# A change to a kernel

A Trainium2 kernel in Tile. Each change is traced through the code before it is run; then its result is given, and at the end why.

## The inputs

From the reference program:

~~~python
D_MODEL = 2048
BATCH = 1
SEQ = 256
DEPTH = 2
HEAD_DIM = 128
ATTN_WIDTH = D_MODEL // 2
N_Q_HEADS = ATTN_WIDTH // HEAD_DIM
N_KV_HEADS = max(1, N_Q_HEADS // 4)
GQA_GROUP = N_Q_HEADS // N_KV_HEADS
KV_WIDTH = N_KV_HEADS * HEAD_DIM
WINDOW = 128
BLOCK = 128
GMLP_WIDTH = D_MODEL - ATTN_WIDTH
GMLP_HEAD_DIM = 128
N_GMLP_HEADS = GMLP_WIDTH // GMLP_HEAD_DIM
CHUNK = 128
IN_WIDTH = ATTN_WIDTH + 2 * KV_WIDTH + 2 * GMLP_WIDTH
D_FF = 5632
CONV_WIDTH = 3
ROPE_THETA = 10000.0
EPS = 1e-6
MASK_VALUE = -1e30
DEPTH_2 = 1
CTX_LEN = 256
GRID_W = 64
N_MOD = 6
D_MIX = D_MODEL
HY_W = D_MIX // 2
HY_GROUPS = 8
HY_ORDER = 2
HY_PROJ = (HY_ORDER + 1) * HY_W
HY_CONV = 3
HY_POS_EMB = 33
HY_FILT_H = 64
HY_TARGET = 1e-2
HY_FAST = 0.3
HY_SLOW = 1.5
SSD_W = D_MIX - HY_W
SSD_HEADDIM = 64
SSD_HEADS = SSD_W // SSD_HEADDIM
SSD_GROUPS = 2
SSD_HPG = SSD_HEADS // SSD_GROUPS
SSD_STATE = 128
SSD_CONV = 3
SSD_CHUNK = 128
SSD_XBC = SSD_W + 2 * SSD_GROUPS * SSD_STATE
def setup_inputs(seed=0):
    out = dict(first_inputs(seed))
    for name, value in second_inputs(seed + 1).items():
        if name != "x":
            out[name + "_2"] = value
    return out
def setup_inputs(seed=0):
    import zlib
    import numpy as np
    out = dict(_drawn_inputs(seed))
    spreads = {}
    factors = {'norm1_g': 3.058,
     'q_norm_g': 8.0,
     'k_norm_g': 8.0,
     'sink': 8.0,
     'sgu_ln_g': 8.0,
     'sgu_ln_b': 8.0,
     'b_s': 7.067,
     'attn_out_g': 5.664,
     'sgu_out_g': 5.943,
     'norm2_g': 5.311,
     'conv_b': 8.0,
     'ctx_2': 6.403,
     'c_ctx_2': 8.0,
     'norm1_w_2': 11.172,
     'hy_conv_b_2': 37.171,
     'filt_freq_2': 2.672,
     'hy_norm_w_2': 56.856,
     'ssd_conv_b_2': 64.0,
     'ssd_d_2': 64.0,
     'ssd_norm_w_2': 56.0,
     'norm2_w_2': 11.215}
    for name, (base, spread) in spreads.items():
        noise = np.random.default_rng([zlib.crc32(name.encode()), seed]).standard_normal(out[name].shape)
        drawn = base * np.exp(spread * noise) if base else spread * noise
        out[name] = jnp.asarray(drawn.astype(out[name].dtype))
    for name, factor in factors.items():
        out[name] = (out[name] * factor).astype(out[name].dtype)
    return out
~~~

## The kernel

This version passes the check below. Parts that the changes do not touch are left out, as marked.

~~~python
import math
from contextlib import ExitStack
import numpy as np
import concourse.bass as bass
import concourse.tile as tile
from concourse import mybir
F32 = mybir.dt.float32
F32R = mybir.dt.float32r
ALU = mybir.AluOpType
AF = mybir.ActivationFunctionType
AX = mybir.AxisListType
PSUM = bass.MemoryType.PSUM
P = 128
T = 256
D = 2048
KT = D // P
NH = 8
FF_T = 44
EPS = 1e-6
UNIT = 16
HALF = 8
MAGIC = 12582912.0
TWO_PI = (6.28125, 0.0019350051879882812, 3.0199159819e-07)
PI_LO = 3.1415925
RAW_BUFS = 3
HI_BUFS = 5
LO_BUFS = 4
HI_AHEAD = 4
LO_AHEAD = 3
MM_BUFS = 5
WO_FIRST = 8
LEAD_IN = (4, 2)
LEAD_O = 3
LEAD_UP = 2
LEAD_DOWN = 2
DOWN_MERGED = True
ADA_UP = 0.17
ADA_DOWN = 0.5
FFN_PIECES = [(0, 15), (15, 30), (30, 44)]
def tiles(w, ks, ms):
    K, M = w.shape
    v = w.reshape(K // P, P, M // P, P)
    return v[ks, :, ms, :]
def order_a(m_list, k_list):
    ks = [k for m in m_list for k in k_list]
    ms = [m for m in m_list for k in k_list]
    return ks, ms
def order_b(m_list, k_list):
    ks = [k for k in k_list for m in m_list]
    ms = [m for k in k_list for m in m_list]
    return ks, ms
def order_m(m_list, k_list, first):
    a, b = order_b(m_list[:first], k_list)
    c, d = order_a(m_list[first:], k_list)
    return a + c, b + d
# ... lines 56 to 84 left out
def units_of(a, ks, ms):
    t = tiles(a, np.array(ks), np.array(ms))
    return t.reshape(-1, UNIT, P, P).transpose(0, 2, 1, 3).reshape(-1, P, UNIT * P)
def cols(v):
    v = np.asarray(v, np.float32).reshape(-1, P)
    return v.T
PV = {}
def _pv(name, n):
    PV[name] = (PV["_n"], n)
    PV["_n"] += n
PV["_n"] = 0
for _l in range(2):
    for _n, _c in (
# ... lines 98 to 108 left out
def host(inp):
# ... lines 110 to 125 left out
    out["ctxT"] = np.ascontiguousarray(f["ctx_2"][0].T.reshape(KT, P, T).transpose(1, 0, 2))
    pv = np.zeros((P, PV["_n"]), np.float32)
    def put(name, v):
        o, n = PV[name]
        pv[:, o:o + n] = cols(v)
    for l in range(2):
        for n in ("norm1_g", "norm2_g", "attn_out_g", "sgu_out_g", "q_norm_g", "k_norm_g", "sgu_ln_g", "sgu_ln_b", "conv_b"):
# ... lines 133 to 148 left out
    put("ssd_d", np.repeat(f["ssd_d_2"][0], 64))
    out["pv"] = pv
    bc = lambda v: np.ascontiguousarray(np.broadcast_to(np.asarray(v, np.float32).reshape(1, -1), (P, v.size)))
    out["sink"] = bc(f["sink"].reshape(-1))
    out["bs"] = np.stack([bc(f["b_s"][l]) for l in range(2)])
    out["wsT"] = np.ascontiguousarray(f["w_s"].transpose(0, 3, 1, 2)).reshape(2, P, NH * P)
    out["cvec"] = np.stack([bc(f["c_2"][0]), bc(f["c_ctx_2"])])
    out["dtv"] = np.concatenate([bc(f["dt_bias_2"][0]), bc(f["a_log_2"][0])], axis=1)
# ... lines 157 to 166 left out
def constants():
# ... lines 168 to 173 left out
    s = np.sin(ang).T
    o["rope"] = np.concatenate([np.concatenate([c, c], 0), np.concatenate([s, -s], 0)], 1).astype(np.float32)
    i = np.arange(T)[:, None]
    j = np.arange(T)[None, :]
    m = np.where(np.abs(i - j) <= 128, 0.0, -1e30).astype(np.float32)
    o["mask"] = np.ascontiguousarray(m.reshape(2, P, T).transpose(1, 0, 2))
    o["ident"] = np.eye(P, dtype=np.float32)
    L = T
    w = 2 * np.pi * (np.arange(L) + 0.5) / (2 * L)
# ... lines 183 to 204 left out
def wait(n):
    for _ in range(n):
        yield
def late(n, g):
    yield from wait(n)
    yield from g
class Act:
    def __init__(self, t):
        self.t = t
        self.pend = set()
class Stream:
    def __init__(self, k, units):
        self.k = k
        self.units = units
        self.raw = {}
        self.his = {}
        self.dma_pos = 0
        self.hi_done = 0
        self.lo_done = 0
        self.cur = None
        self.cur_id = -1
        self.off = HALF
        self.halves = {}
        self.limit = 1 << 30
    def pump_dma(self, upto=1 << 30, after=None):
        nc = self.k.nc
        while self.dma_pos < min(self.units, self.lo_done // 2 + RAW_BUFS, upto):
            t = self.k.p_raw.tile([P, UNIT * P], F32, tag="raw", name="raw")
            w = self.k.i["wst"][self.dma_pos]
            if self.dma_pos == 0:
                h = HALF * P
                nc.sync.dma_start(out=t[:, :h], in_=w[:, :h])
                if after is not None:
                    after()
                nc.sync.dma_start(out=t[:, h:], in_=w[:, h:])
            else:
                nc.sync.dma_start(out=t, in_=w)
            self.raw[self.dma_pos] = t
            self.dma_pos += 1
    def emit_hi(self):
        u, half = divmod(self.hi_done, 2)
        if u >= self.units:
            return False
        self.pump_dma()
        sl = self.raw[u][:, half * HALF * P:(half + 1) * HALF * P]
        hi = self.k.p_hi.tile([P, HALF, P], F32R, tag="hi", name="hi")
        self.k.nc.scalar.copy(out=hi.rearrange("p a b -> p (a b)"), in_=sl)
        self.his[self.hi_done] = (hi, sl)
        self.hi_done += 1
        return True
    def emit_lo(self):
        if self.lo_done >= 2 * self.units:
            return False
        u, half = divmod(self.lo_done, 2)
        hi, sl = self.his.pop(self.lo_done)
        lo = self.k.p_lo.tile([P, HALF, P], F32R, tag="lo", name="lo")
# ... lines 261 to 266 left out
        if half == 1:
            self.raw.pop(u)
            self.pump_dma()
        return True
    def prefetch(self, cur):
        while self.hi_done < min(cur + HI_AHEAD, self.limit):
            if not self.emit_hi():
                break
        while self.lo_done < min(cur + LO_AHEAD, self.limit, self.hi_done):
            if not self.emit_lo():
                break
    def advance(self):
        self.halves.pop(self.cur_id, None)
        self.cur_id += 1
        self.prefetch(self.cur_id)
        self.cur = self.halves[self.cur_id]
        self.off = 0
    def tile(self, n=1):
        if self.off == HALF:
            self.advance()
        if self.off % 4 == 0:
            self.k.tick()
        o = self.off
        self.off += n
        hi, lo = self.cur
        return (
            hi[:, o:o + n].rearrange("p a b -> p (a b)"),
            lo[:, o:o + n].rearrange("p a b -> p (a b)"),
        )
class Prog:
    def __init__(self, tc, i, o, ctx):
        self.tc = tc
        self.nc = tc.nc
        self.i = i
        self.o = o
        self.ctx = ctx
        self.gens = []
        self.flags = set()
        self.rate = 0.0
    def pool(self, name, bufs=1, space=None, ctx=None):
        kw = {"space": space} if space is not None else {}
        return (ctx or self.ctx).enter_context(self.tc.tile_pool(name=name, bufs=bufs, **kw))
    def add(self, g):
        self.gens.append(g)
        return g
    def tick(self):
        for g in list(self.gens):
            try:
                next(g)
            except StopIteration:
                self.gens.remove(g)
    def drain(self, g=None):
        n = 0
        while self.gens if g is None else g in self.gens:
            self.tick()
            n += 1
            assert n < 10000
    def until(self, *names):
        while not all(n in self.flags for n in names):
            yield
    def need(self, act, k):
        n = 0
        while k in act.pend:
            self.tick()
            n += 1
            assert n < 10000, k
    def setup(self, units):
# ... lines 334 to 340 left out
        self.x = self.p_act.tile([P, KT, T], F32, name="x")
        self.u = [Act(self.p_act.tile([P, KT, 2, T], F32R, name=f"u{n}")) for n in range(2)]
        c = self.p_const
        self.pv = c.tile([P, PV["_n"]], F32, name="pv")
        self.ident = c.tile([P, P], F32, name="ident")
        self.ones = c.tile([P, P], F32, name="ones")
        self.eps = c.tile([P, 1], F32, name="eps")
        self.warm = c.tile([P, 1], F32, name="warm")
        self.acc = c.tile([P, T], F32, name="acc")
        self.vx = c.tile([P, T], F32, name="vx")
        self.rx = c.tile([P, T], F32, name="rx")
        self.vn = c.tile([P, 2], F32, name="vn")
        self.rn = c.tile([P, 2], F32, name="rn")
        self.mod = c.tile([P, 2, 96, 2], F32, name="mod")
        self.hdn = c.tile([64, T], F32, name="hdn")
        self.st = Stream(self, units)
    def col(self, name, j=0):
        o, n = PV[name]
        return self.pv[:, o + j:o + j + 1]
    def mmps(self):
        return self.p_mm.tile([P, 512], F32, tag="mm", name="mm")
    def aux(self):
        return self.p_aux.tile([P, 512], F32, tag="aux", name="aux")
    def mm3(self, d, hi, lo, act, k, first, last):
        nc = self.nc
        self.need(act, k)
        a = act.t[:, k]
        nc.tensor.matmul(d, lhsT=hi, rhs=a[:, 0], start=first, stop=False)
        nc.tensor.matmul(d, lhsT=hi, rhs=a[:, 1], start=False, stop=False)
        nc.tensor.matmul(d, lhsT=lo, rhs=a[:, 0], start=False, stop=last)
    def mm_a(self, ps, act, k, first, last, merged=False, dst=0):
        nc = self.nc
        hi, lo = self.st.tile()
        if merged:
            self.mm3(ps[:, dst * T:(dst + 1) * T], hi, lo, act, k, first, last)
            return
        self.need(act, k)
        a = act.t[:, k]
        nc.tensor.matmul(ps, lhsT=hi, rhs=a.rearrange("p a b -> p (a b)"), start=first, stop=False)
        nc.tensor.matmul(ps[:, T:2 * T], lhsT=lo, rhs=a[:, 0], start=False, stop=last)
    def mm_b(self, pss, act, k, n, first, last):
        nc = self.nc
        hi, lo = self.st.tile(n)
        self.need(act, k)
        for h in range(2):
            ps = pss[h][:, :n * P]
            ah = act.t[:, k, 0, h * P:(h + 1) * P]
            al = act.t[:, k, 1, h * P:(h + 1) * P]
            nc.tensor.matmul(ps, lhsT=ah, rhs=hi, start=first, stop=False)
            nc.tensor.matmul(ps, lhsT=ah, rhs=lo, start=False, stop=False)
            nc.tensor.matmul(ps, lhsT=al, rhs=hi, start=False, stop=last)
    def gemm_a(self, act, ks=range(KT), merged=False):
        return self.gemm_m(1, act, ks, merged)[0]
    def gemm_m(self, count, act, ks=range(KT), merged=False):
        pss = [self.mmps() for _ in range(count)]
        ks = list(ks)
        for n, k in enumerate(ks):
            for ps in pss:
                self.mm_a(ps, act, k, n == 0, n == len(ks) - 1, merged)
        return pss
    def put_hi(self, act, k, src, scale=None):
        nc = self.nc
        d = act.t[:, k, 0]
        if scale is None:
            nc.scalar.copy(out=d, in_=src)
        else:
            nc.scalar.activation(out=d, in_=src, func=AF.Copy, scale=scale)
    def put_lo(self, act, k, src, scale=None):
        nc = self.nc
        d = act.t[:, k]
        if scale is None:
            nc.vector.tensor_tensor(out=d[:, 1], in0=src, in1=d[:, 0].bitcast(F32), op=ALU.subtract)
        else:
            nc.vector.scalar_tensor_tensor(
                out=d[:, 1], in0=src, scalar=scale, in1=d[:, 0].bitcast(F32), op0=ALU.mult, op1=ALU.subtract
            )
        act.pend.discard(k)
    def sq(self, pool, src, first, acc):
        if first:
            self.nc.scalar.activation(out=acc, in_=src, func=AF.Square)
            return None
        s = pool.tile([P, T], F32, tag="sq", name="sq", bufs=2)
        self.nc.scalar.activation(out=s, in_=src, func=AF.Square)
        return s
    def sq_add(self, s, acc):
        if s is not None:
            self.nc.vector.tensor_tensor(out=acc, in0=acc, in1=s, op=ALU.add)
    def norm(self, name, r, acc, n, v=None, nat=None):
        nc = self.nc
        self.flags.discard(name)
        ps = self.aux()
        nc.tensor.matmul(ps[:, :T], lhsT=self.ones, rhs=acc, start=True, stop=True)
        w = T
        if nat is not None:
            for h in range(2):
                nc.tensor.matmul(
                    ps[:, T + h:T + h + 1], lhsT=acc[:, h * P:(h + 1) * P], rhs=self.ones[:, 0:1], start=True, stop=True
                )
        yield
        nc.scalar.activation(out=r, in_=ps[:, :T], func=AF.Sqrt, scale=1.0 / n, bias=self.eps)
        if nat is not None:
            rn, vn = nat
            nc.scalar.activation(out=rn, in_=ps[:, T:T + 2], func=AF.Sqrt, scale=1.0 / n, bias=self.eps)
            nc.vector.tensor_scalar(
                out=vn, in0=ps[:, T:T + 2], scalar1=1.0 / n, scalar2=EPS, op0=ALU.mult, op1=ALU.add
            )
        if v is not None:
            nc.vector.tensor_scalar(out=v, in0=ps[:, :T], scalar1=1.0 / n, scalar2=EPS, op0=ALU.mult, op1=ALU.add)
        yield
        nc.vector.reciprocal(out=r, in_=r)
        if nat is not None:
            nc.vector.reciprocal(out=rn, in_=rn)
        self.flags.add(name)
    def warm_sqrt(self):
        self.nc.scalar.activation(out=self.warm, in_=self.eps, func=AF.Sqrt)
    def load_x(self):
        nc = self.nc
        nc.gpsimd.memset(self.ones, 1.0)
        nc.gpsimd.memset(self.eps, EPS)
        o, n = PV["norm1_g0"]
        assert o == 0
        nc.scalar.dma_start(out=self.pv[:, 0:n], in_=self.i["pv"][:, 0:n])
        xq = lambda q: nc.sync.dma_start(out=self.x[:, 2 * q:2 * q + 2], in_=self.i["xT"][:, 2 * q:2 * q + 2])
        xq(0)
        self.st.pump_dma(1, after=lambda: xq(1))
        xq(2)
        self.st.pump_dma(2)
        for q in (3, 4, 5):
            xq(q)
        self.st.pump_dma(3)
        for q in (6, 7):
            xq(q)
        nc.sync.dma_start(out=self.pv[:, n:], in_=self.i["pv"][:, n:])
        nc.sync.dma_start(out=self.ident, in_=self.i["ident"])
        self.u[0].pend = set(range(KT))
        self.st.limit = 2
        self.add(self.first_norm())
    def first_norm(self):
        nc = self.nc
        for k in range(KT):
            xk = self.x[:, k]
            g = self.col("norm1_g0", k)
            self.put_hi(self.u[0], k, xk, scale=g)
            self.put_lo(self.u[0], k, xk, scale=g)
            self.st.limit += 1
            if k % 2 == 0:
                yield
        self.st.limit = 1 << 30
        for k in range(KT):
            xk = self.x[:, k]
            if k == 0:
                nc.scalar.activation(out=self.acc, in_=xk, func=AF.Square)
            else:
                s = (self.vx, self.rx)[k % 2]
                nc.scalar.activation(out=s, in_=xk, func=AF.Square)
                yield
                nc.vector.tensor_tensor(out=self.acc, in0=self.acc, in1=s, op=ALU.add)
                yield
        yield from wait(2)
        yield from self.norm("nx", self.rx, self.acc, D, v=self.vx, nat=(self.rn, self.vn))
    def mixer(self, l, ps0):
        nc = self.nc
        u0, u1 = self.u
        with ExitStack() as ctx:
            p = self.pool(f"mix{l}", ctx=ctx)
            rope = p.tile([P, 512], F32, name="rope")
            mask = p.tile([P, 2, T], F32, name="mask")
            sink = p.tile([P, NH], F32, name="sink")
            qb = p.tile([P, NH, P], F32, name="qb")
            wsT = p.tile([P, NH, P], F32, name="wsT")
            nc.sync.dma_start(out=rope, in_=self.i["rope"])
            nc.sync.dma_start(out=mask, in_=self.i["mask"])
            nc.sync.dma_start(out=sink, in_=self.i["sink"][:, l * NH:(l + 1) * NH])
            nc.sync.dma_start(out=qb, in_=self.i["bs"][l].rearrange("p (h q) -> p h q", h=NH))
            nc.sync.dma_start(out=wsT, in_=self.i["wsT"][l].rearrange("p (h q) -> p h q", h=NH))
            kg = p.tile([P, 512], F32, tag="pt", name="kg", bufs=1)
            qrot = p.tile([P, NH, T], F32, name="qrot")
            kn = p.tile([P, 2, T], F32, name="kn")
            v = p.tile([P, 2, T], F32, name="v")
            gv = p.tile([P, 2, NH * P], F32, name="gv")
            qs = p.tile([P, 2, NH], F32, name="qs")
            acca = p.tile([P, T], F32, name="acca")
            accs = p.tile([P, T], F32, name="accs")
            fl = lambda n: f"{n}.{l}"
            def tmp(tag, bufs=2):
                return p.tile([P, T], F32, tag=tag, name=tag, bufs=bufs)
            def qk(ps, h, is_q):
                c1 = tmp("c1")
                s = tmp("s", 3)
                nc.scalar.copy(out=c1, in_=ps[:, T:])
                yield
                nc.vector.tensor_tensor(out=s, in0=ps[:, :T], in1=c1, op=ALU.add)
                yield from wait(2)
                cg = rope if is_q else kg
                if is_q and h >= 6:
                    yield from self.until(fl(f"k{h - 6}"))
                sq = tmp("sq")
                nc.scalar.activation(out=sq, in_=s, func=AF.Square)
                dst = qrot[:, h]
                t2 = tmp("t2")
                nc.vector.tensor_tensor(out=dst, in0=s, in1=cg[:, :T], op=ALU.mult)
                nc.vector.tensor_tensor(out=t2[0:64], in0=s[64:128], in1=cg[64:128, T:], op=ALU.mult)
                nc.vector.tensor_tensor(out=t2[64:128], in0=s[0:64], in1=cg[0:64, T:], op=ALU.mult)
                nc.vector.tensor_tensor(out=dst, in0=dst, in1=t2, op=ALU.add)
                yield from wait(2)
                a = self.aux()
                if is_q:
                    for b in range(2):
                        nc.tensor.matmul(
                            a[:, b:b + 1], lhsT=sq[:, b * P:(b + 1) * P], rhs=self.ones[:, 0:1], start=True, stop=True
                        )
                    yield
                    nc.vector.tensor_copy(out=qs[:, :, h], in_=a[:, 0:2])
                    self.flags.add(fl(f"q{h}"))
                    return
                nc.tensor.matmul(a[:, :T], lhsT=self.ones, rhs=sq, start=True, stop=True)
                yield
                w = kn[:, h - 6]
                nc.vector.tensor_scalar(out=w, in0=a[:, :T], scalar1=1.0 / P, scalar2=None, op0=ALU.mult)
                yield from self.until("nx")
                nc.vector.scalar_tensor_tensor(out=w, in0=self.vx, scalar=EPS, in1=w, op0=ALU.mult, op1=ALU.add)
                yield from wait(2)
# ... lines 563 to 565 left out
                nc.vector.tensor_tensor(out=w, in0=qrot[:, h], in1=w, op=ALU.mult)
                self.flags.add(fl(f"k{h - 6}"))
            def v_ev(pss):
                for b in range(2):
                    nc.scalar.activation(out=v[:, b], in_=pss[b][:, :T], func=AF.Copy, scale=self.rn[:, b:b + 1])
                self.flags.add(fl("v"))
                return
                yield
            def quad(g, b):
                s = p.tile([P, 4, T], F32, tag="s4", name="s4", bufs=1)
                for h2 in range(2):
# ... lines 577 to 583 left out
                    for hh in (2 * h2, 2 * h2 + 1):
                        h = 4 * g + hh
                        nc.vector.scalar_tensor_tensor(
                            out=s[:, hh], in0=a[:, (hh % 2) * T:(hh % 2 + 1) * T], scalar=qs[:, b, h:h + 1],
                            in1=mask[:, b], op0=ALU.mult, op1=ALU.add,
                        )
                mx = p.tile([P, 4], F32, tag="mx", name="mx", bufs=2)
                es = p.tile([P, 4], F32, tag="es", name="es", bufs=2)
                den = p.tile([P, 4], F32, tag="den", name="den", bufs=2)
                yield
                nc.vector.tensor_reduce(out=mx, in_=s, axis=AX.X, op=ALU.max)
                nc.vector.tensor_tensor(out=mx, in0=mx, in1=sink[:, 4 * g:4 * g + 4], op=ALU.max)
                nc.vector.tensor_tensor(out=es, in0=sink[:, 4 * g:4 * g + 4], in1=mx, op=ALU.subtract)
                nc.vector.tensor_scalar(out=mx, in0=mx, scalar1=-1.0, scalar2=None, op0=ALU.mult)
                yield from wait(2)
# ... lines 599 to 611 left out
                pt = p.tile([P, 2, 4, P], F32, tag="pt", name="pt", bufs=1)
                for kb in range(2):
                    a = self.aux()
                    for hh in range(4):
                        nc.tensor.transpose(a[:, hh * P:(hh + 1) * P], s[:, hh, kb * P:(kb + 1) * P], self.ident)
                    yield
                    nc.scalar.copy(out=pt[:, kb].rearrange("p a b -> p (a b)"), in_=a)
                self.flags.add(fl(f"t{g}{b}"))
                yield from wait(2)
                a = self.aux()
# ... lines 622 to 629 left out
                q4 = p.tile([P, 4, P], F32, tag="pt", name="q4", bufs=1)
# ... lines 631 to 638 left out
                for hh in range(4):
# ... lines 640 to 649 left out
                    if b == 1:
                        u1.pend.discard(h)
                self.flags.add(fl(f"o{g}{b}"))
            def attention():
                yield from self.until(*[fl(f"q{h}") for h in range(8)], fl("k0"), fl("k1"), fl("v"))
                e = p.tile([P, 2], F32, name="qe")
                nc.vector.tensor_scalar(out=e, in0=self.vn, scalar1=EPS, scalar2=None, op0=ALU.mult)
# ... lines 657 to 663 left out
                for g in range(2):
                    for b in range(2):
                        self.add(quad(g, b))
                        yield from self.until(fl(f"t{g}{b}"))
                yield from self.until(fl("o11"))
                yield from wait(2)
                yield from self.norm(fl("ra"), acca, acca, NH * P)
            def gate_bias():
                for j in range(2):
                    a = self.aux()
                    nc.tensor.matmul(
                        a, lhsT=self.ones, rhs=wsT[:, 4 * j:4 * j + 4].rearrange("p a b -> p (a b)"), start=True, stop=True
                    )
                    yield
                    for hh in range(4):
                        h = 4 * j + hh
                        nc.vector.scalar_tensor_tensor(
                            out=qb[:, h], in0=a[:, hh * P:(hh + 1) * P], scalar=self.col(f"sgu_ln_b{l}", h), in1=qb[:, h],
                            op0=ALU.mult, op1=ALU.add,
                        )
                    yield
            def gv_ev(pss, n):
# ... lines 686 to 694 left out
                rr = p.tile([P, 2], F32, name="rr")
                mvs = []
                for b in range(2):
                    st = p.tile([P, 2, 6], F32, tag="bn", name="bn", bufs=2)
                    mv = p.tile([P, 2], F32, tag="mv", name="mv", bufs=2)
                    for m in range(2):
                        nc.vector.bn_stats(out=st[:, m], in_=gv[:, b, m * 512:(m + 1) * 512])
                    nc.vector.bn_aggr(out=mv, in_=st)
                    mvs.append(mv)
                yield from wait(2)
# ... lines 705 to 708 left out
                for b in range(2):
# ... lines 710 to 712 left out
                    )
                self.flags.add(fl("ln"))
            def gu_ev(ps, h):
                c1 = tmp("c1")
# ... lines 717 to 722 left out
                nc.scalar.activation(out=s, in_=s, func=AF.Gelu_apprx_tanh)
                while fl("ln") not in self.flags:
                    yield
                    if fl("ln") in self.flags:
                        yield from wait(2)
                a = self.aux()
                for c in range(2):
                    nc.tensor.matmul(
                        a[:, c * P:(c + 1) * P], lhsT=gv[:, c, h * P:(h + 1) * P], rhs=wsT[:, h], start=True, stop=True
                    )
                yield
                t = p.tile([P, 2, P], F32, tag="t2", name="t2", bufs=2)
                for c in range(2):
                    nc.vector.scalar_tensor_tensor(
                        out=t[:, c], in0=a[:, c * P:(c + 1) * P], scalar=self.col(f"sgu_ln_g{l}", h), in1=qb[:, h],
                        op0=ALU.mult, op1=ALU.add,
                    )
                nc.vector.tensor_tensor(out=s, in0=s, in1=t.rearrange("p a b -> p (a b)"), op=ALU.mult)
                yield from wait(2)
                gcol = self.col(f"sgu_out_g{l}", h)
                self.put_hi(u1, 8 + h, s, scale=gcol)
                q = self.sq(p, s, h == 0, accs)
                yield
                self.put_lo(u1, 8 + h, s, scale=gcol)
                self.sq_add(q, accs)
                if h == NH - 1:
                    yield from wait(2)
                    yield from self.norm(fl("rs"), accs, accs, NH * P)
            u1.pend = set(range(KT))
            def rope_gains():
                yield from wait(8 if l == 0 else 0)
                nc.vector.tensor_scalar(out=kg, in0=rope, scalar1=self.col(f"k_norm_g{l}"), scalar2=None, op0=ALU.mult)
                nc.vector.tensor_scalar(out=rope, in0=rope, scalar1=self.col(f"q_norm_g{l}"), scalar2=None, op0=ALU.mult)
            self.add(rope_gains())
            if l == 0:
                ps0 = self.gemm_m(LEAD_IN[0], u0)
            else:
                self.add(self.norm("nx", self.rx, self.acc, D, v=self.vx, nat=(self.rn, self.vn)))
            for j in range(10):
                n = 2 * j if ps0 else 0
                ps = ps0.pop(0) if ps0 else self.gemm_a(u0)
                if j < 2:
                    self.add(late(n, qk(ps, 6 + j, False)))
                else:
                    self.add(late(n, qk(ps, j - 2, True)))
            pss = [self.mmps(), self.mmps()]
            for k in range(KT):
                self.mm_b(pss, u0, k, 2, k == 0, k == KT - 1)
            self.add(v_ev(pss))
            self.add(gate_bias())
            self.add(attention())
            for n in range(2):
                pss = [self.mmps(), self.mmps()]
                for k in range(KT):
                    self.mm_b(pss, u0, k, 4, k == 0, k == KT - 1)
# ... lines 778 to 781 left out
            def wo_ev(ps, m):
                yield from self.until(fl("ra"), fl("rs"))
                xm = self.x[:, m]
                for d, r in ((0, acca), (1, accs)):
# ... lines 786 to 794 left out
                self.sq_add(q, self.acc)
            self.flags.discard("nx")
            m = 0
            while m < 16:
# ... lines 799 to 811 left out
    def ffn(self, l, next_gain, ps0):
        nc = self.nc
        u0, u1 = self.u
        with ExitStack() as ctx:
            p = self.pool(f"ffn{l}", ctx=ctx)
            self.add(self.ada(p, l))
            def up_ev(ps, c, res, j):
                h = p.tile([P, T], F32, tag="h", name="h", bufs=3)
                a = p.tile([P, T], F32, tag="a", name="a", bufs=4)
                yield from self.until("nx")
                nc.vector.tensor_tensor(out=h, in0=ps[:, :T], in1=self.rx, op=ALU.mult)
                yield from wait(2)
# ... lines 824 to 836 left out
                if len(res) == 1:
                    yield from wait(2)
                    nc.scalar.activation(out=a, in_=a, func=AF.Silu)
                    self.flags.add((l, c))
                    return
                yield from self.until((l, c - FF_T))
                g = res[0]
                nc.vector.tensor_tensor(out=g, in0=g, in1=a, op=ALU.mult)
# ... lines 845 to 848 left out
            def down_ev(ps, m, last):
                xm = self.x[:, m]
                nc.vector.tensor_tensor(out=xm, in0=xm, in1=ps[:, :T], op=ALU.add)
                if not DOWN_MERGED:
                    nc.vector.tensor_tensor(out=xm, in0=xm, in1=ps[:, T:], op=ALU.add)
                if not last:
                    return
                yield from wait(2)
                if next_gain is not None:
                    self.put_hi(u0, m, xm, scale=self.col(next_gain, m))
                q = self.sq(p, xm, m == 0, self.acc)
                yield
                if next_gain is not None:
                    self.put_lo(u0, m, xm, scale=self.col(next_gain, m))
                self.sq_add(q, self.acc)
            for pi, (j0, j1) in enumerate(FFN_PIECES):
# ... lines 865 to 872 left out
                for j in range(j0, j1):
                    res = []
                    for c in (j, FF_T + j):
                        ps = ps0.pop(0) if ps0 else self.gemm_a(u0, merged=True)
                        if not res:
                            u1.pend.add(j - j0)
                        self.add(up_ev(ps, c, res, j - j0))
# ... lines 880 to 883 left out
                while m < 16:
                    for ps in self.gemm_m(LEAD_DOWN if m == 0 else 1, u1, range(j1 - j0), merged=DOWN_MERGED):
                        if last and m == 0 and next_gain is not None:
                            u0.pend = set(range(KT))
                        self.add(down_ev(ps, m, last))
                        m += 1
            self.warm_sqrt()
            self.flags.discard("nx")
            pss = self.gemm_m(LEAD_IN[1], u0) if l == 0 else None
            self.drain()
            return pss
    def ada(self, p, l):
# ... lines 896 to 898 left out
        sc = p.tile([P, na, D], F32, name="sc")
        nc.sync.dma_start(out=sc, in_=self.i["cvec"][0:na].rearrange("a p d -> p a d"))
        ring = {}
        nxt = 0
        def load():
            nonlocal nxt
            if nxt < len(js):
                t = p.tile([P, D], F32, tag="ad", name="ad", bufs=2)
                nc.sync.dma_start(out=t, in_=self.i["ada"][js[nxt]])
                ring[js[nxt]] = t
                nxt += 1
# ... lines 910 to 920 left out
        for j in js:
            raw = ring.pop(j)
            for hf in range(2):
                for a in range(na):
# ... lines 925 to 928 left out
                    junk = p.tile([P, D // 2], F32, tag="junk", name="junk", bufs=1)
# ... lines 930 to 936 left out
    def modulation(self, a, chunk, dst):
        nc = self.nc
        o, _ = PV["b_ada"]
        m = self.mod[:, a, 16 * chunk:16 * chunk + 16]
        nc.vector.tensor_tensor(out=dst, in0=m[:, :, 0], in1=m[:, :, 1], op=ALU.add)
        nc.vector.tensor_tensor(
            out=dst, in0=dst, in1=self.pv[:, o + 16 * chunk:o + 16 * chunk + 16], op=ALU.add,
        )
    def gain(self, a, chunk, wname, dst):
        o, _ = PV[wname]
        self.modulation(a, chunk, dst)
        self.nc.vector.scalar_tensor_tensor(
            out=dst, in0=dst, scalar=1.0, in1=self.pv[:, o:o + 16], op0=ALU.add, op1=ALU.mult
        )
    def ctx_stats(self, p):
        nc = self.nc
        self.accc = p.tile([P, T], F32, name="accc")
        self.gc = p.tile([P, KT], F32, name="gc")
        self.shc = p.tile([P, KT], F32, name="shc")
        for q in range(4):
            cx = p.tile([P, 4, T], F32, tag="cx", name="cx", bufs=2)
            nc.sync.dma_start(out=cx, in_=self.i["ctxT"][:, 4 * q:4 * q + 4])
            for _ in range(8):
                yield
# ... lines 961 to 967 left out
    def ctx_norm(self, p):
        nc = self.nc
        u0 = self.u[0]
        yield from self.until("nc")
        self.gain(1, 1, "norm1_w", self.gc)
        self.modulation(1, 0, self.shc)
        for q in range(4):
            cx = p.tile([P, 4, T], F32, tag="cx", name="cx", bufs=2)
            nc.sync.dma_start(out=cx, in_=self.i["ctxT"][:, 4 * q:4 * q + 4])
            for _ in range(4):
                yield
            for k in range(4):
                t = p.tile([P, T], F32, tag="ct", name="ct", bufs=2)
# ... lines 981 to 989 left out
    def filter_mlp(self, p):
        nc = self.nc
        fw = p.tile([64, 131], F32, name="fw")
        ft = p.tile([33, T], F32, name="ft")
        nc.sync.dma_start(out=fw, in_=self.i["fw12"])
        nc.sync.dma_start(out=ft, in_=self.i["feats"])
        yield from wait(16)
        src = ft
        for n in range(2):
# ... lines 999 to 1002 left out
            y = p.tile([64, T], F32, tag="fy", name="fy", bufs=2)
            kk = p.tile([64, T], F32, tag="fk", name="fk", bufs=1)
# ... lines 1005 to 1022 left out
    def conv(self, ps, c, pre, a, rows):
        nc = self.nc
        w = T // rows
        av = a.rearrange("p (r w) -> p r w", r=rows)
        pv = ps.rearrange("p (r w) -> p r w", r=rows)
        nc.scalar.activation(
            out=a, in_=ps, func=AF.Identity, scale=self.col(f"{pre}_w1", c), bias=self.col(f"{pre}_b", c)
        )
        yield
        nc.vector.scalar_tensor_tensor(
            out=av[:, :, 1:w], in0=pv[:, :, 0:w - 1], scalar=self.col(f"{pre}_w0", c), in1=av[:, :, 1:w],
            op0=ALU.mult, op1=ALU.add,
        )
        nc.vector.scalar_tensor_tensor(
            out=av[:, :, 0:w - 1], in0=pv[:, :, 1:w], scalar=self.col(f"{pre}_w2", c), in1=av[:, :, 0:w - 1],
            op0=ALU.mult, op1=ALU.add,
        )
    def norm_all(self, p, act, g, sh, burst, per):
# ... lines 1041 to 1045 left out
        for k in range(KT + 2):
            if k < KT:
                t = p.tile([P, T], F32, tag="t2", name="t2", bufs=4)
# ... lines 1049 to 1062 left out
    def block2(self):
        with ExitStack() as ctx:
            p = self.pool("b2", ctx=ctx)
            g1 = p.tile([P, KT], F32, name="g1")
            with ExitStack() as ctx2:
                pp = self.pool("ssd", ctx=ctx2)
                held = self.ssd(pp, g1)
            with ExitStack() as ctx2:
                pp = self.pool("hy", ctx=ctx2)
                self.hyena(pp, g1, held)
    def ssd(self, pp, g1):
        nc = self.nc
        u0, u1 = self.u
        st_ = self.st
        xs = pp.tile([P, 8, T], F32, name="xs")
        cT = pp.tile([P, 2, T], F32, name="cT")
        bT = pp.tile([P, 2, T], F32, name="bT")
        st = pp.tile([P, 2, 2, 512], F32, name="st")
        dtl = pp.tile([P, 2, 32], F32, name="dtl")
        acs = pp.tile([P, 2, 32], F32, name="acs")
        acT = pp.tile([32, T], F32, name="acT")
        tri = pp.tile([P, 2, 2, T + 1], F32, name="tri")
        with ExitStack() as ctx3:
            pc = self.pool("ctx", ctx=ctx3)
            gl = pc.tile([P, KT], F32, name="gl")
            shl = pc.tile([P, KT], F32, name="shl")
            self.gain(0, 1, "norm1_w", gl)
            self.modulation(0, 0, shl)
            self.modulation(0, 2, g1)
            st_.limit = st_.cur_id + 1 + 4
            st_.prefetch(st_.cur_id + 1)
            self.add(self.norm_all(pc, u1, gl, shl, 3, 2))
            self.tick()
            wd = pc.tile([P, KT, 32], F32, tag="xw", name="wd", bufs=1)
            dtv = pc.tile([P, 64], F32, name="dtv")
# ... lines 1098 to 1100 left out
            wdh = pc.tile([P, KT, 32], F32R, name="wdh")
            wdl = pc.tile([P, KT, 32], F32R, name="wdl")
            bcn = pc.tile([P, 2, 2, P], F32, name="bcn")
            xcn = pc.tile([P, 2, 8 * P], F32, name="xcn")
            dt4 = pc.tile([P, 4, 32], F32, name="dt4")
            dta = pc.tile([P, 4, 32], F32, name="dta")
            wct = pc.tile([P, 2, 32], F32, name="wct")
            def lat_ev(ps, m):
                if m < 8:
                    dst = xs[:, m]
                elif m < 10:
                    dst = bT[:, m - 8]
                else:
                    dst = cT[:, m - 10]
                yield from self.conv(ps[:, :T], m, "ssd", dst, 4)
                yield
                nc.scalar.activation(out=dst, in_=dst, func=AF.Silu)
                self.flags.add(f"lat{m}")
            def ctx_ev(ps, m):
                a = pc.tile([P, T], F32, tag="ca", name="ca", bufs=2)
# ... lines 1121 to 1125 left out
                for b in range(2):
                    nc.tensor.transpose(q[:, b * P:(b + 1) * P], a[:, b * P:(b + 1) * P], self.ident)
                yield
                dst = xcn[:, :, m * P:(m + 1) * P] if m < 8 else bcn[:, :, m - 8]
                nc.scalar.copy(out=dst, in_=q[:, :T].rearrange("p (a b) -> p a b", a=2))
                self.flags.add(f"ctx{m}")
            def dt_gen():
                for _ in range(4):
# ... lines 1134 to 1150 left out
                sp = lambda nm: pc.tile([P, 4, 32], F32, tag=nm, name=nm, bufs=1)
# ... lines 1152 to 1183 left out
                def cums(base, off, strict):
                    for lt in range(2):
                        for d in range(2):
                            js = [j for j in range(2) if j == lt or (j < lt) == ((d == 0) != strict)]
                            m = 1 - d if strict else d
                            o = 1 - d
                            for n, j in enumerate(js):
                                nc.tensor.matmul(
                                    a[:, base + lt * 32 + d * 16:base + lt * 32 + d * 16 + 16],
                                    lhsT=tri[:, m, j, lt * P + o:lt * P + o + P],
                                    rhs=dta[:, off + j, d * 16:d * 16 + 16], start=n == 0, stop=n == len(js) - 1,
                                )
# ... lines 1196 to 1203 left out
                for lt in range(2):
                    nc.tensor.transpose(b[:32, lt * P:(lt + 1) * P], acs[:, lt], self.ident)
                yield
                nc.vector.tensor_copy(out=acT, in_=b[:32, :T])
                self.flags.add("dt")
            def states():
                yield from self.until("dt", *[f"ctx{m}" for m in range(10)])
                for d in range(2):
                    pss = [self.mmps(), self.mmps()]
                    for s in range(2):
                        xw = pc.tile([P, 16, 64], F32, tag="xw", name="xw", bufs=1)
# ... lines 1215 to 1225 left out
                    for g in range(2):
                        nc.scalar.copy(out=st[:, d, g], in_=pss[g])
            views = []
            for m in (8, 9):
                ps = self.mmps()
                for k in range(KT):
                    hi, lo = st_.tile()
# ... lines 1233 to 1243 left out
            views = None
            st_.limit = 1 << 30
            self.add(dt_gen())
            for m in range(8):
                pl = self.mmps()
                for k in range(KT):
                    hi, lo = st_.tile()
# ... lines 1251 to 1260 left out
        with ExitStack() as ctx3:
            pc = self.pool("lat", ctx=ctx3)
            xn = pc.tile([P, 2, 8 * P], F32, name="xn")
            gm = pc.tile([P, 2, 2, 384], F32, name="gm")
            accg = [self.vx, self.rx]
            def prep():
                def trans(s, q):
                    a = self.aux()
                    for j in range(4):
                        nc.tensor.transpose(a[:, j * P:(j + 1) * P], xs[:, 4 * q + j, s * P:(s + 1) * P], self.ident)
                    yield
                    nc.scalar.copy(out=xn[:, s, q * 512:(q + 1) * 512], in_=a)
                for g in range(2):
# ... lines 1274 to 1285 left out
                    for s in range(2):
                        yield from trans(s, g)
                    self.flags.add(f"prep{g}")
            def pair(j):
                g = j // 4
# ... lines 1291 to 1293 left out
                sel = pc.tile([32, 2, P], F32, tag="sel", name="sel", bufs=1)
# ... lines 1295 to 1300 left out
                def bc(hh):
                    h = 2 * j + hh
                    a = self.aux()
                    for d in range(2):
                        r = d * 16 + h
                        nc.tensor.matmul(
                            a[:, d * T:(d + 1) * T], lhsT=self.ident[:32, r:r + 1].to_broadcast([32, P]), rhs=acT,
                            start=True, stop=True,
                        )
                    return a
                def diff(hh, a):
                    h = 2 * j + hh
                    e = pc.tile([P, 2, 384], F32, tag="e", name="e", bufs=2)
                    for d, s, l0, l1, off in parts:
                        nc.vector.tensor_scalar(
                            out=e[:, d, off:off + l1 - l0], in0=a[:, d * T + l0:d * T + l1],
                            scalar1=acs[:, s, d * 16 + h:d * 16 + h + 1], scalar2=0.0, op0=ALU.subtract, op1=ALU.min,
                        )
                    return e
                def weigh(hh, e):
                    h = 2 * j + hh
                    for d, s, l0, l1, off in parts:
                        nc.vector.scalar_tensor_tensor(
                            out=e[:, d, off:off + l1 - l0], in0=e[:, d, off:off + l1 - l0],
                            scalar=dtl[:, s, d * 16 + h:d * 16 + h + 1], in1=gm[:, g, d, off:off + l1 - l0],
                            op0=ALU.mult, op1=ALU.mult,
                        )
                def mix(hh, e):
                    h = 2 * j + hh
                    for n, (d, s, l0, l1, off) in enumerate((parts[0], parts[3], parts[1], parts[2])):
                        nc.tensor.matmul(
                            py[hh * 64:(hh + 1) * 64, l0:l1], lhsT=xn[:, s, h * 64:(h + 1) * 64],
                            rhs=e[:, d, off:off + l1 - l0], start=n == 0, stop=n == 3,
                        )
# ... lines 1335 to 1354 left out
                ef = pc.tile([P, 512], F32, tag="ef", name="ef", bufs=1)
# ... lines 1356 to 1368 left out
            def zg_ev(ps, j):
                g = j // 4
                z = pc.tile([P, T], F32, tag="z", name="z", bufs=2)
# ... lines 1372 to 1404 left out
    def hyena(self, pp, g1, held):
        nc = self.nc
        u0, u1 = self.u
        dft = pp.tile([P, 2, 512], F32, name="dft")
        idft = pp.tile([P, 4, T], F32, name="idft")
        nc.scalar.dma_start(out=dft, in_=self.i["dft"])
        nc.scalar.dma_start(out=idft, in_=self.i["idft"])
        def filt(c, res):
            f3 = pp.tile([64, 512], F32, tag="f3", name="f3", bufs=1)
            wn = pp.tile([P, 2, 2 * P], F32, tag="wn", name="wn", bufs=1)
# ... lines 1415 to 1417 left out
            hw = pp.tile([P, 2, 2, 2, P], F32, tag="hw", name="hw", bufs=1)
            pm = pp.tile([P, 2, 2, 2, P], F32, tag="pm", name="pm", bufs=1)
            kf = pp.tile([P, 2, 2, 2, P], F32, tag="kf", name="kf", bufs=3)
            rn = pp.tile([P, 2], F32, tag="rn", name="rn", bufs=3)
# ... lines 1422 to 1458 left out
        def convs(ps, c, i, res):
            a = pp.tile([P, T], F32, tag="hc", name="hc", bufs=7)
            res.append(a)
            yield from self.conv(ps[:, :T], i * 8 + c, "hy", a, 4)
            self.flags.add(f"hc{c}.{i}")
        def hy(c, fres, cres):
# ... lines 1465 to 1468 left out
            for o in range(2):
# ... lines 1470 to 1472 left out
                zb = pp.tile([P, T], F32, tag="zb", name="zb", bufs=2)
                nc.scalar.activation(out=zb, in_=z, func=AF.Copy, scale=self.col(f"hy_bias{o}", c))
                yield
                zn = pp.tile([P, 2, P], F32, tag="zn", name="zn", bufs=2)
# ... lines 1477 to 1485 left out
                ta = pp.tile([P, 2, 2, P], F32, tag="ta", name="ta", bufs=1)
                tb = pp.tile([P, 2, 2, P], F32, tag="tb", name="tb", bufs=1)
# ... lines 1488 to 1491 left out
                y = pp.tile([P, 4, P], F32, tag="y", name="y", bufs=1)
# ... lines 1493 to 1507 left out
            sq = pp.tile([P, T], F32, tag="hq", name="hq", bufs=1)
# ... lines 1509 to 1538 left out
        def wout_ev(ps, m):
            xm = self.x[:, m]
            nc.vector.scalar_tensor_tensor(
                out=xm, in0=ps, scalar=g1[:, m:m + 1], in1=xm, op0=ALU.mult, op1=ALU.add
            )
            yield
            s = self.sq(pp, xm, m == 0, self.acc)
            yield
            self.sq_add(s, self.acc)
# ... lines 1548 to 1550 left out
        for m in range(nf):
            for k in range(8, 16):
                hi, lo = self.st.tile()
                self.mm3(pss[m], hi, lo, u0, k, k == 8 and m % 2 == 0, False)
        for m in range(nf):
            for k in range(8):
                hi, lo = self.st.tile()
# ... lines 1558 to 1567 left out
    def mlp(self):
        nc = self.nc
        u0, u1 = self.u
        with ExitStack() as ctx:
            p = self.pool("mlp", ctx=ctx)
            g2 = p.tile([P, KT], F32, name="g2")
            gl = p.tile([P, KT], F32, name="gl2")
            shl = p.tile([P, KT], F32, name="shl2")
# ... lines 1576 to 1580 left out
            def up_ev(ps, j):
                c1 = p.tile([P, T], F32, tag="c1", name="c1", bufs=2)
                s = p.tile([P, T], F32, tag="s", name="s", bufs=4)
                nc.scalar.copy(out=c1, in_=ps[:, T:])
                yield
                nc.vector.tensor_tensor(out=s, in0=ps[:, :T], in1=c1, op=ALU.add)
                nc.vector.scalar_tensor_tensor(out=s, in0=s, scalar=0.0, in1=s, op0=ALU.max, op1=ALU.mult)
                yield from wait(2)
                self.put_hi(u0, j, s)
                yield
                self.put_lo(u0, j, s)
            def down_ev(ps, m, last):
                xm = self.x[:, m]
                for h in range(2):
                    nc.vector.scalar_tensor_tensor(
                        out=xm, in0=ps[:, h * T:(h + 1) * T], scalar=g2[:, m:m + 1], in1=xm, op0=ALU.mult, op1=ALU.add
                    )
                if last:
                    yield from wait(2 if m < 15 else 0)
                    s = self.sq(p, xm, m == 0, self.acc)
                    yield
                    self.sq_add(s, self.acc)
# ... lines 1603 to 1641 left out
def kernel(**inputs):
# ... lines 1643 to 1646 left out
    i = {
        n: nc.dram_tensor(f"in_{n}", a.shape, mybir.dt.from_np(a.dtype), kind="ExternalInput").ap()
        for n, a in arrays.items()
    }
    o = {"out": nc.dram_tensor("out", (P, KT, T), F32, kind="ExternalOutput").ap()}
# ... lines 1652 to 1657 left out
~~~

## The check

Each version is built for the chip and then run in the instruction-level simulator with its race detector on. The run must end, and the outputs must be finite and agree with the reference within bounds. A version can fail by a data race, a semaphore race, a deadlock, NaN or inf, wrong values, a read of memory that it has not written, or a refusal by the build. The simulator fills memory that was never written with NaN and refuses most reads of bytes that still belong to an earlier tile. Tile gives a tile its slot at its first write; tiles of one tag take their slots in the order in which the code first writes them, while other ready work may be reordered; a deadlock over slots is found when the kernel is built.

## Change 1, to the kernel above

~~~diff
--- before.py
+++ after.py
@@ -226,16 +226,15 @@
         self.off = HALF
         self.halves = {}
         self.limit = 1 << 30
-    def pump_dma(self, upto=1 << 30, after=None):
+    def pump_dma(self, upto=1 << 30, split=None):
         nc = self.k.nc
         while self.dma_pos < min(self.units, self.lo_done // 2 + RAW_BUFS, upto):
             t = self.k.p_raw.tile([P, UNIT * P], F32, tag="raw", name="raw")
             w = self.k.i["wst"][self.dma_pos]
-            if self.dma_pos == 0:
+            if split is not None:
                 h = HALF * P
                 nc.sync.dma_start(out=t[:, :h], in_=w[:, :h])
-                if after is not None:
-                    after()
+                split()
                 nc.sync.dma_start(out=t[:, h:], in_=w[:, h:])
             else:
                 nc.sync.dma_start(out=t, in_=w)
@@ -462,16 +461,13 @@
         nc.scalar.dma_start(out=self.pv[:, 0:n], in_=self.i["pv"][:, 0:n])
         xq = lambda q: nc.sync.dma_start(out=self.x[:, 2 * q:2 * q + 2], in_=self.i["xT"][:, 2 * q:2 * q + 2])
         xq(0)
-        self.st.pump_dma(1, after=lambda: xq(1))
+        self.st.pump_dma(1, split=lambda: xq(1))
         xq(2)
-        self.st.pump_dma(2)
-        for q in (3, 4, 5):
-            xq(q)
-        self.st.pump_dma(3)
-        for q in (6, 7):
-            xq(q)
-        nc.sync.dma_start(out=self.pv[:, n:], in_=self.i["pv"][:, n:])
-        nc.sync.dma_start(out=self.ident, in_=self.i["ident"])
+        self.st.pump_dma(2, split=lambda: xq(3))
+        xq(4)
+        self.st.pump_dma(3, split=lambda: xq(5))
+        xq(6)
+        xq(7)
         self.u[0].pend = set(range(KT))
         self.st.limit = 2
         self.add(self.first_norm())
@@ -482,7 +478,7 @@
             g = self.col("norm1_g0", k)
             self.put_hi(self.u[0], k, xk, scale=g)
             self.put_lo(self.u[0], k, xk, scale=g)
-            self.st.limit += 1
+            self.st.limit = 2 + (k + 1) // 2
             if k % 2 == 0:
                 yield
         self.st.limit = 1 << 30
@@ -508,11 +504,6 @@
             sink = p.tile([P, NH], F32, name="sink")
             qb = p.tile([P, NH, P], F32, name="qb")
             wsT = p.tile([P, NH, P], F32, name="wsT")
-            nc.sync.dma_start(out=rope, in_=self.i["rope"])
-            nc.sync.dma_start(out=mask, in_=self.i["mask"])
-            nc.sync.dma_start(out=sink, in_=self.i["sink"][:, l * NH:(l + 1) * NH])
-            nc.sync.dma_start(out=qb, in_=self.i["bs"][l].rearrange("p (h q) -> p h q", h=NH))
-            nc.sync.dma_start(out=wsT, in_=self.i["wsT"][l].rearrange("p (h q) -> p h q", h=NH))
             kg = p.tile([P, 512], F32, tag="pt", name="kg", bufs=1)
             qrot = p.tile([P, NH, T], F32, name="qrot")
             kn = p.tile([P, 2, T], F32, name="kn")
@@ -531,6 +522,7 @@
                 yield
                 nc.vector.tensor_tensor(out=s, in0=ps[:, :T], in1=c1, op=ALU.add)
                 yield from wait(2)
+                yield from self.until(fl("gain"))
                 cg = rope if is_q else kg
                 if is_q and h >= 6:
                     yield from self.until(fl(f"k{h - 6}"))
@@ -749,11 +741,22 @@
                     yield from wait(2)
                     yield from self.norm(fl("rs"), accs, accs, NH * P)
             u1.pend = set(range(KT))
-            def rope_gains():
-                yield from wait(8 if l == 0 else 0)
+            def consts():
+                if l == 0:
+                    yield from wait(5)
+                    o, n = PV["norm1_g0"]
+                    nc.sync.dma_start(out=self.pv[:, n:], in_=self.i["pv"][:, n:])
+                    nc.sync.dma_start(out=self.ident, in_=self.i["ident"])
+                nc.sync.dma_start(out=rope, in_=self.i["rope"])
+                nc.sync.dma_start(out=mask, in_=self.i["mask"])
+                nc.sync.dma_start(out=sink, in_=self.i["sink"][:, l * NH:(l + 1) * NH])
+                nc.sync.dma_start(out=qb, in_=self.i["bs"][l].rearrange("p (h q) -> p h q", h=NH))
+                nc.sync.dma_start(out=wsT, in_=self.i["wsT"][l].rearrange("p (h q) -> p h q", h=NH))
+                yield from wait(6 if l == 0 else 2)
                 nc.vector.tensor_scalar(out=kg, in0=rope, scalar1=self.col(f"k_norm_g{l}"), scalar2=None, op0=ALU.mult)
                 nc.vector.tensor_scalar(out=rope, in0=rope, scalar1=self.col(f"q_norm_g{l}"), scalar2=None, op0=ALU.mult)
-            self.add(rope_gains())
+                self.flags.add(fl("gain"))
+            self.add(consts())
             if l == 0:
                 ps0 = self.gemm_m(LEAD_IN[0], u0)
             else:
~~~

### Trace

1. The diff, hunk by hunk.
 - `pump_dma`: `after` becomes `split`. The two-DMA form is now chosen by `split is not None` instead of `self.dma_pos == 0`. It touches tag `raw` (RAW_BUFS = 3) and `i["wst"]`.
 - `load_x`: units 0, 1 and 2 are all loaded in halves with `xq(1)`, `xq(3)`, `xq(5)` between them. The DMAs of `pv[:, n:]` and `ident` leave this function.
 - `first_norm`: `st.limit` goes from `+= 1` per k to `2 + (k + 1) // 2`.
 - `mixer` head: five DMAs (`rope`, `mask`, `sink`, `qb`, `wsT`) leave.
 - `qk`: new `until(fl("gain"))` after the add into `s`.
 - `rope_gains` becomes generator `consts`, which issues all seven moved DMAs, then writes `kg` and `rope`, then sets the flag.

2. Does `load_x` still write all of `x` and three units? `xq(0)`; `pump_dma(1)` has bound min(units, 0 + 3, 1) = 1, so unit 0's two halves with `xq(1)` between; `xq(2)`; `pump_dma(2)` does unit 1 with `xq(3)`; `xq(4)`; unit 2 with `xq(5)`; `xq(6)`, `xq(7)`. Quarters 0 to 7 each appear once, two KT rows each, so 16 rows. Each pump call runs one trip, so no `split` callback fires twice. The halves `t[:, :h]` and `t[:, h:]` with h = 1024 cover 2048 columns. Later pumps from `emit_hi` and `emit_lo` pass no `split` and load whole units. All three raw slots are free at the start.

3. Can the slower limit leave `self.halves[self.cur_id]` missing? `tile()` calls `advance()` before `tick()`. In layer 0, `gemm_m(4, u0)` takes four tiles per k, so one tick per k and one half per two k.
 - Half 0: limit 2, so hi to min(4, 2) = 2 and lo to 2; half 0 exists.
 - Tick 1 does k = 0 in `first_norm` (limit 2 + 0 = 2) and yields. Tick 2 does k = 1 (limit 3) and k = 2 (limit 3).
 - Half 1, after tick 2: limit 3, hi to 3, lo to 3; exists.
 - Half h after 2h ticks has seen k up to 4h − 2, limit 2h + 1, above h. Half 4, after tick 8 (k = 14): limit 9, so cur + 3 = 7 binds lo.
 - Tick 9 does k = 15 and then sets `1 << 30`. No later line lowers it in this generator.
 So every half is split before its use.

4. Does `need(act, k)` still end? At k the tick count is k + 1, and `first_norm` has released rows up to 2k. Row k is already out of `pend`, so no additional ticks arise there.

5. Are raw tiles there when hi wants them? Half 6 is unit 3; `pump_dma` inside `emit_hi` allows `dma_pos` up to lo_done // 2 + 3. With hi 6 reached from cur = 3, lo has already passed 2 by the preceding prefetches (lo 5 at cur 2), so unit 3 is issued. The DMA waits on slot release by unit 0's reads, which are earlier in code.

6. Who writes `pv[:, n:]` before the first read in layer 0? `consts` is added after `first_norm`. It yields on ticks 1 to 5 (`wait(5)`), so it issues its DMAs at tick 6, then yields on ticks 6 to 11 and writes the gains at tick 12. `load_x` and `first_norm` use only `col("norm1_g0", k)`, the columns `0:n`, asserted to start at 0 and loaded on the scalar queue. `norm` uses `ones` and `eps`, both memset. The four leading GEMMs use 64 tiles, 16 ticks, and no reader of other `pv` columns is added until they end. `k_norm_g0` and `q_norm_g0` are read at tick 12, after the DMA in code. So those bytes are written first.

7. `ident`, `mask`, `sink`, `qb`, `wsT`: `quad`, `gate_bias` and `gu_ev` read them. `gate_bias` is added after the tenth GEMM and the v GEMM; `quad` starts after q and k flags. In layer 0 all writes are issued at tick 6. A DMA's landing is ordered by the semaphores Tile generates; the Trainium skill on DMA says that completion semaphore, not the queue, is the ordering available, and that is what a traced dependency supplies.

8. Layer 1: `ps0` holds two tiles. `consts` is first in `gens`; the first tick comes in `gemm_a` at j = 2. Tick 1 issues five DMAs; ticks 1 and 2 are the yields of `wait(2)`; tick 3 writes `kg`, `rope` and the flag. `ident` and the rest of `pv` remain from layer 0, since both live in `p_const`.

9. Does the new `until` hold `s` too long (bufs = 3) or stall the GEMMs? Layer 0: flag at tick 12, the first `qk` runs at tick 17, so it never yields there. Layer 1: head 6 copies `c1` at tick 1, adds into `s` at tick 2, yields at 2 and 3 for `wait(2)`, and meets the flag at tick 4, set at tick 3. Head 7 is later by `late(2, ...)`. No `qk` yields on it, so spacing and the count of live `s` and `c1` tiles are unchanged. `fl("gain")` carries the layer number, so layer 0's flag cannot release layer 1.

10. Tag `pt`, bufs = 1: is `kg` still the first written? `pt` and `q4` come from `quad`, behind `k0` and `k1`, and those flags follow the reads of `kg`, which follow `gain`. The order `kg`, then `pt`, `q4` holds, and `kg` has its last reader traced before.

11. Can the sync queue lock up, with the constant DMAs behind weight DMAs? At tick 6 the queued weight loads wait for raw slots, released by lo splits. None of that chain reads `rope` or `pv[:, n:]`. Conversely `pv[:, n:]` meets only reads of disjoint columns; even a wait on them would point at earlier code. No backward edge results.

12. Operands and names: the moved DMAs stay HWDGE on sync, DRAM to SBUF with the same shapes. In `consts`, `o, n` are its own locals, used only when l == 0. `PV` is global. No tile grows. Hidden parts of `program`, `setup` and `kernel` might touch `pv[:, n:]` before tick 6; no printed line does.

13. Weighing: no fault followed. The riskiest new access is the late `pv[:, n:]` and `rope` pair read by the `tensor_scalar` writes of `kg` and `rope`; it closes because both DMAs precede them inside `consts`, and `until(fl("gain"))` precedes every read of `cg`. The forecast is a pass, with residual risk in left-out lines.

Verdict before the run: it passes the check (chance of passing: 92 in 100).

### Result

The version passed the check.

## Why change 1 passed

A near version read memory that it had not written, or went out of bounds:

~~~text
RuntimeError: Attempt to read data for sbuf tensor kg_12171 (id: 1438) accessed memory that's potentially conflicting with
  - sc_3242 (line 900, 
~~~

From that version to this one:

~~~diff
--- before.py
+++ after.py
@@ -523,4 +523,5 @@
                 nc.vector.tensor_tensor(out=s, in0=ps[:, :T], in1=c1, op=ALU.add)
                 yield from wait(2)
+                yield from self.until(fl("gain"))
                 cg = rope if is_q else kg
                 if is_q and h >= 6:
@@ -752,7 +753,8 @@
                 nc.sync.dma_start(out=qb, in_=self.i["bs"][l].rearrange("p (h q) -> p h q", h=NH))
                 nc.sync.dma_start(out=wsT, in_=self.i["wsT"][l].rearrange("p (h q) -> p h q", h=NH))
-                yield from wait(6)
+                yield from wait(6 if l == 0 else 2)
                 nc.vector.tensor_scalar(out=kg, in0=rope, scalar1=self.col(f"k_norm_g{l}"), scalar2=None, op0=ALU.mult)
                 nc.vector.tensor_scalar(out=rope, in0=rope, scalar1=self.col(f"q_norm_g{l}"), scalar2=None, op0=ALU.mult)
+                self.flags.add(fl("gain"))
             self.add(consts())
             if l == 0:
~~~

The risk is the program order of the writes of `kg` and `rope` against `qk`'s reads through `cg`. Tile orders a read only after writes traced before it, and the check refuses most reads of bytes that still belong to an earlier tile.

The near version has `yield from wait(6)` for both layers and no `until(fl("gain"))`. In layer 1, `consts` then issues its DMAs at tick 1 and writes `kg` at tick 7. Head 6 of `qk` copies at tick 1, adds at tick 2, yields in `wait(2)` at ticks 2 and 3, and reads `cg[:, :T]`, which is `kg`, at tick 4. That read comes three ticks before any write. The message names a read of `kg` over bytes of `sc`. `sc` belongs to `ada`, which `ffn` starts, so the failing layer is likely layer 1, after layer 0's `ffn`; the message does not name the layer.

In layer 0 the write falls at tick 12 and the first `qk` runs at tick 17, so `wait(6)` is safe there.

This version writes at tick 3 in layer 1, and `yield from self.until(fl("gain"))` bars `qk` until the gains are written. By the count, `wait(2)` alone would suffice; that is not run.

The order comes from the code, the refusal from the check and message.

On a chip. No chip run of this version is shown, and a pass in the simulator leaves that open.

The trace in hindsight. Steps 8 and 9 decided it: gains at tick 3 in layer 1, head 6 meeting the flag at tick 4, and tick 12 against tick 17 in layer 0. These recount correctly, as do the limits in step 3. Step 13 names the late `pv[:, n:]` and `rope` loads and the flag, which is the risk the near run exposes, though the trace did not count the margin of one tick as fragile. Step 12 left open whether unprinted lines touch `pv` early; this pass shows no such fault in the simulator.

To carry over. When constant loads move into a generator, count ticks for each layer up to the first consumer's read, since the lead-in differs; a flag set after the write and awaited by the reader keeps the order whatever the count.
